# A change to a kernel

A Trainium2 kernel in raw Bass. Each change is traced through the code before it is run; then its result is given, and at the end why.

## The inputs

From the reference program:

~~~python
D_MODEL = 1024
BATCH = 1
SEQ = 512
DEPTH = 2
GRID_W = 64
CTX_LEN = 256
ROPE_THETA = 10000.0
Q_BLOCK = 128
EPS = 1e-6
CHUNK = 128
A_GROUPS = 4
A_GROUP_DIM = D_MODEL // 8
D_A = A_GROUPS * A_GROUP_DIM
B_HEADS = 8
B_KV_HEADS = 2
B_HEAD_DIM = 128
EV_A_END = 2 * D_A
EV_Q_END = EV_A_END + B_HEADS * B_HEAD_DIM
EV_K_END = EV_Q_END + B_KV_HEADS * B_HEAD_DIM
EV_IN = EV_K_END + B_KV_HEADS * B_HEAD_DIM
EV_OUT = D_A + B_HEADS * B_HEAD_DIM
D_C = D_MODEL // 2
CONV_W = 31
MLA_HEADS = 8
MLA_NOPE = 128
MLA_ROPE = 64
MLA_V = 128
Q_LORA = D_MODEL // 2
KV_LORA = D_MODEL // 4
OD_C_END = 2 * D_C
OD_Q_END = OD_C_END + Q_LORA
OD_IN = OD_Q_END + KV_LORA + MLA_ROPE
OD_OUT = D_C + MLA_HEADS * MLA_V
D_FF = 2816
FFN_CONV_W = 3
kernel_name = "hybrid_gmlp_gqa_conformer_mla_convffn_dit"
_drawn_inputs = setup_inputs
def setup_inputs(seed: int = 0) -> dict:
    key = jax.random.key(seed)
    ks = iter(jax.random.split(key, 40))
    ne, no = (DEPTH + 1) // 2, DEPTH // 2
    def nrm(shape, scale):
        return jax.random.normal(next(ks), shape, jnp.float32) * scale
    def gain(shape):
        return 1.0 + nrm(shape, 0.05)
    return dict(
        x=nrm((BATCH, SEQ, D_MODEL), 1.0),
        c=nrm((BATCH, D_MODEL), 1.0),
        ctx=nrm((BATCH, CTX_LEN, D_MODEL), 1.0),
        c_ctx=nrm((D_MODEL,), 1.0),
        mod_w=nrm((DEPTH, D_MODEL, 6 * D_MODEL), 0.5 * D_MODEL ** -0.5),
        mod_b=nrm((DEPTH, 6 * D_MODEL), 0.02),
        norm_g=gain((DEPTH, 4, D_MODEL)),
        ffn_w_in=nrm((DEPTH, D_MODEL, 2 * D_FF), D_MODEL ** -0.5),
        ffn_conv_w=nrm((DEPTH, FFN_CONV_W, D_FF), FFN_CONV_W ** -0.5),
        ffn_conv_b=nrm((DEPTH, D_FF), 0.02),
        ffn_w_out=nrm((DEPTH, D_FF, D_MODEL), D_FF ** -0.5),
        ev_w_in=nrm((ne, D_MODEL, EV_IN), D_MODEL ** -0.5),
        ev_a_ln=jnp.stack([gain((ne, D_A)), nrm((ne, D_A), 0.02)], axis=1),
        ev_w_s=nrm((ne, A_GROUPS, CHUNK, CHUNK), CHUNK ** -0.5),
        ev_b_s=1.0 + nrm((ne, A_GROUPS, CHUNK), 0.1),
        ev_qk_g=gain((ne, 2, B_HEAD_DIM)),
        ev_w_out=nrm((ne, EV_OUT, D_MODEL), EV_OUT ** -0.5),
        od_w_in=nrm((no, D_MODEL, OD_IN), D_MODEL ** -0.5),
        od_conv_w=nrm((no, CONV_W, D_C), CONV_W ** -0.5),
        od_conv_b=nrm((no, D_C), 0.02),
        od_c_ln=jnp.stack([gain((no, D_C)), nrm((no, D_C), 0.02)], axis=1),
        od_g_cq=gain((no, Q_LORA)),
        od_g_ckv=gain((no, KV_LORA)),
        od_w_uq=nrm((no, Q_LORA, MLA_HEADS * (MLA_NOPE + MLA_ROPE)), Q_LORA ** -0.5),
        od_w_ukv=nrm((no, KV_LORA, MLA_HEADS * (MLA_NOPE + MLA_V)), KV_LORA ** -0.5),
        od_w_out=nrm((no, OD_OUT, D_MODEL), OD_OUT ** -0.5),
    )
def setup_inputs(seed=0):
    import zlib
    import numpy as np
    out = dict(_drawn_inputs(seed))
    spreads = {}
    factors = {'ffn_conv_b': 7.616,
     'ev_b_s': 2.799,
     'ev_qk_g': 8.0,
     'od_conv_b': 56.976,
     'od_g_cq': 8.0,
     'od_g_ckv': 6.766,
     'od_conv_w': 3.437,
     'od_c_ln': 4.201}
    for name, (base, spread) in spreads.items():
        noise = np.random.default_rng([zlib.crc32(name.encode()), seed]).standard_normal(out[name].shape)
        drawn = base * np.exp(spread * noise) if base else spread * noise
        out[name] = jnp.asarray(drawn.astype(out[name].dtype))
    for name, factor in factors.items():
        out[name] = (out[name] * factor).astype(out[name].dtype)
    return out
~~~

## The kernel

This version passes the check below. Parts that the changes do not touch are left out, as marked.

~~~python
from contextlib import ExitStack
import numpy as np
import concourse.bass as bass
from concourse import mybir
P = 128
F32 = mybir.dt.float32
F32R = mybir.dt.float32r
ALU = mybir.AluOpType
ACT = mybir.ActivationFunctionType
AX_X = mybir.AxisListType.X
D = 1024
KD = D // P
LAT, CTX = 512, 256
TOK = LAT + CTX
LT, NT = LAT // P, TOK // P
FF = 2816
JF = FF // P
HEADS = 8
SLOT = 2048
EPS = 1e-6
KIB = 1024
# ... lines 22 to 27 left out
UQ0 = OD0 + N_ODZ
UKV0 = UQ0 + N_UQ
ODO0 = UKV0 + N_UKV
# ... lines 31 to 35 left out
def build(nc, x, ctx, cvec, wpack, modw, modb, normg, ffcw, rope_ev, rope_od, qkg, aln, wsT, bs,
          odcw, odcln, gcq, gckv, out):
    es = ExitStack()
    with es:
        BASE = 16 * KIB + 128
        def at(name, off, shape, dt=F32):
            return nc.alloc_sbuf_tensor_at(name, shape, dt, offset=BASE + off)
        def sem(name):
            return es.enter_context(nc.semaphore(name))
        R_X, R_HT, R_A = 0, 24 * KIB, 72 * KIB
        R_RAW, R_WH, R_WL, R_MOD, R_GM, R_C = (138 * KIB, 154 * KIB, 170 * KIB, 186 * KIB, 194 * KIB, 202 * KIB)
# ... lines 47 to 50 left out
        w_hi = [at(f"w_hi{i}", R_WH + i * 8 * KIB, [P, SLOT], F32R) for i in range(2)]
        w_lo = [at(f"w_lo{i}", R_WL + i * 8 * KIB, [P, SLOT], F32R) for i in range(2)]
# ... lines 53 to 64 left out
        ident = const("ident", [P, P])
# ... lines 66 to 82 left out
        rsum = const("rsum", [P, 2])
# ... lines 84 to 90 left out
        cat_ev = at("cat_ev", R_A, [P, 12, TOK])
        cat_od = at("cat_od", R_A, [P, 12, LAT])
# ... lines 93 to 115 left out
        qTh = [at(f"qTh{i}", R_HT + (36 + i) * KIB, [P, P], F32R) for i in range(2)]
        qTl = [at(f"qTl{i}", R_HT + (38 + i) * KIB, [P, P], F32R) for i in range(2)]
# ... lines 118 to 121 left out
        cqh = at("cqh", R_A + 33 * KIB, [P, 4, LAT], F32R)
        cql = at("cql", R_A + 41 * KIB, [P, 4, LAT], F32R)
        zq = at("zq", R_GM, [P, LT, 512])
        zkv = at("zkv", R_MOD, [P, NT, 320])
# ... lines 126 to 138 stand in the diff
        gkv = const("gkv", [P, 2])
        kr2 = at("kr2", R_A + 52 * KIB, [P, NT, P])
        ev_t = [at(f"ev_t{i}", R_A + (8 + 3 * i) * KIB, [P, TOK]) for i in range(2)]
        csd = at("csd", R_A + 49 * KIB, [P, 2, LT, 32])
        rA = at("rA", R_A + 50 * KIB, [P, 256])
        rB = at("rB", R_A + 51 * KIB, [P, 256])
# ... lines 145 to 148 left out
        PS = es.enter_context(nc.psum_tensor("PS", [P, 8, 512], F32))
        MODBANK, SELBANK = 6, 7
        def ps2(b, n):
            return PS[:, b:b + 2, :].rearrange("p a b -> p (a b)")[:, 0:n]
        landed = [sem(f"landed{i}") for i in range(2)]
        wh_ready, wl_ready, w_used = sem("wh_ready"), sem("wl_ready"), sem("w_used")
# ... lines 155 to 175 left out
        def S(stage, what):
            name = {id(NORMS): "pre", id(OUTS): "out"}.get(id(family(stage)), stage)
            if (name, what) not in sems:
                sems[(name, what)] = sem(f"{name}_{what}")
            return sems[(name, what)]
# ... lines 181 to 183 left out
        def barrier(eng):
            k = phase.get(id(eng), 0) + 1
            phase[id(eng)] = k
            eng.drain().then_inc(arrived, 1)
            eng.wait_ge(arrived, 4 * k)
# ... lines 189 to 192 left out
        def round_hi(act, n, i=None, step=2):
            r, more = n % 2, (0 if i is None else i)
            act.wait_ge(landed[r], (more * (step // 2) + (n // 2 + 1)) * 16)
            if n >= 2:
                act.wait_ge(w_used, more * step + (n - 1))
            nc.scalar.activation(w_hi[r][:, :], w_raw[r][:, :], ACT.Copy).then_inc(wh_ready, 1)
        def take_lo(dve, n, i=None, step=2):
            r, more = n % 2, (0 if i is None else i)
            dve.wait_ge(wh_ready, more * step + (n + 1))
            nc.vector.tensor_tensor(w_lo[r][:, :], w_raw[r][:, :], w_hi[r][:, :].bitcast(F32),
                                    ALU.subtract).then_inc(wl_ready, 1)
        def weights(pe, n, i=None, step=2):
            pe.wait_ge(wl_ready, (0 if i is None else i) * step + (n + 1))
        def split_mm(outs, wh, wl, xs, start, stop):
            last = None
            for o, (xh, _) in zip(outs, xs):
                nc.tensor.matmul(o, wh, xh, start=start, stop=False)
            for o, (_, xl) in zip(outs, xs):
                nc.tensor.matmul(o, wh, xl, start=False, stop=False)
            for o, (xh, _) in zip(outs, xs):
                last = nc.tensor.matmul(o, wl, xh, start=False, stop=stop)
            return last
# ... lines 215 to 228 left out
        def token_slot(ns, n, tiles, width, between=lambda step: None):
# ... lines 230 to 241 left out
        def w_load(sp, n, i=None):
            r, more = n % 2, (0 if i is None else i)
            if n >= 2:
                sp.wait_ge(wl_ready, more * 2 + (n - 1))
            src = wpack[n] if i is None else wpack[bass.ds(i * 2 + n, 1)].rearrange("a p c -> (a p) c")
            sp.dma_start(w_raw[r][:, :], src).then_inc(landed[r], 16)
# ... lines 248 to 294 left out
        def power(pool, st, col, done="rstd", count=1):
# ... lines 296 to 372 left out
        def out_pe(pe, st, n0, kt, tiles, before=None):
# ... lines 374 to 423 left out
        def out_act(act, st, n0, kt, tiles, A, n_next, before=None):
# ... lines 425 to 459 left out
        def out_dve(dve, st, n0, kt, tiles, A, layer, which, n_next, before=None):
# ... lines 461 to 552 left out
        def ffn_act(act, st, layer, n0, tok, after):
            def slot(u, i, last=False):
# ... lines 555 to 563 left out
                if tok > LAT:
                    nc.scalar.activation(y[:, LAT:TOK], PS[:, b + 2, 0:256], ACT.Identity, bias=cws[u2][:, 3:4],
                                         scale=cws[u2][:, 1:2])
# ... lines 567 to 577 left out
        def ffn_dve(dve, st, layer, n0, tok, A, q0, after):
# ... lines 579 to 616 left out
            with dve.Fori(0, (JF - 2 - rest) // 2) as i:
                slot(rest, i)
# ... lines 619 to 629 stand in the diff
                if u >= 1:
                    pe.wait_ge(S(st, "qTl"), u)
# ... lines 632 to 649 stand in the diff
                        nc.tensor.matmul(o, qh, KTl[:, h // 4, ks], start=False, stop=False)
                        last = nc.tensor.matmul(o, ql, KTh[:, h // 4, ks], start=False, stop=True)
                last.then_inc(S(st, "s"), 1)
            for u in range(2):
                if not odd:
                    q_transpose(u)
# ... lines 656 to 665 stand in the diff
                last.then_inc(S(st, "ptr"), 1)
                if u + 2 < len(U):
# ... lines 668 to 671 left out
                if u >= 1:
                    pe.wait_ge(S(st, "ocopy"), u)
                for j in range(nk):
                    c = h * P if odd else (h // 4) * P
                    last = nc.tensor.matmul(PS[:, 7, 0:P], V[:, k0 + j, c:c + P], PT[u % 2][:, j * P:(j + 1) * P],
# ... lines 677 to 690 stand in the diff
                    act.wait_ge(S(st, "ptr"), u - len(Pb) + 1)
                act.wait_ge(S(st, "max"), u + 1)
# ... lines 693 to 701 stand in the diff
                    exps(u + 1)
                act.wait_ge(S(st, "ptr"), u + 1)
# ... lines 704 to 714 stand in the diff
                if u >= 2:
# ... lines 716 to 719 left out
                nc.vector.tensor_scalar(m, m, -scale, None, ALU.mult).then_inc(S(st, "max"), 1)
# ... lines 721 to 726 stand in the diff
            def q_low(u):
                if not odd and u < len(U):
                    dve.wait_ge(S(st, "qT"), u + 1)
                    nc.vector.tensor_tensor(qTl[u % 2][:, :], PS[:, 6, 0:P], qTh[u % 2][:, :].bitcast(F32), ALU.subtract)\
                        .then_inc(S(st, "qTl"), 1)
# ... lines 732 to 737 left out
            for u, (h, t, nk, k0) in enumerate(U):
# ... lines 739 to 742 left out
                extra(u)
# ... lines 744 to 749 stand in the diff
            nc.vector.tensor_tensor(x0, x0, cs, ALU.mult)
            nc.vector.tensor_tensor(x1, x1, cs, ALU.mult)
            dve.drain()
            nc.vector.tensor_tensor(x0, x0, tA, ALU.subtract)
            nc.vector.tensor_tensor(x1, x1, tB, ALU.add)
            dve.drain()
        block = es.enter_context(nc.Block())
        CLN = 24
# ... lines 758 to 761 left out
        def _(sp):
# ... lines 763 to 777 left out
            sp.wait_ge(S("eva", "qtr"), len(units(False)))
# ... lines 779 to 781 left out
            for u in range(2, 2 + 4 * MODB):
                w_load(sp, F10 + u + 2)
                if u + 1 < 2 + 4 * MODB:
# ... lines 785 to 790 stand in the diff
            if (NSLOT - n) % 2:
                w_load(sp, NSLOT - 1)
# ... lines 793 to 797 left out
        def _(pool):
# ... lines 799 to 802 left out
            nc.gpsimd.affine_select(out=ident[:, :], in_=ident[:, :], compare_op=ALU.not_equal, fill=1.0,
                                    base=0, pattern=[[-1, P]], channel_multiplier=1).then_inc(S("init", "ident"), 1)
# ... lines 805 to 807 left out
            for qk, s in enumerate(QK_SLOTS):
# ... lines 809 to 824 left out
                pool.drain().then_inc(S("evz", "rope"), 1)
            power(pool, "vln", lnmv[:, :, 1])
            barrier(pool)
# ... lines 828 to 831 left out
            barrier(pool)
            barrier(pool)
            out_pool(pool, "evo", NT)
            prenorm_pool(pool, "pre1", NT)
            out_pool(pool, "ffo0", NT)
# ... lines 837 to 843 stand in the diff
            out_pool(pool, "ffo1", LT)
        @block.scalar
        def _(act):
# ... lines 847 to 857 left out
            nc.scalar.activation(s32[:, :, 0:2], sT[:, :, :], ACT.Copy).then_inc(S("init", "silu"), 1)
# ... lines 859 to 867 left out
            for s in range(N_EVZ):
# ... lines 869 to 888 left out
                if s == 7:
                    act.wait_ge(S("evz", "rope"), len(QK_SLOTS))
                    load_const(act, "aln", alnb[:, :, :], aln)
                if s in (8, 9):
                    act.wait_ge(w_used, EV0 + s + 1)
# ... lines 894 to 898 left out
            barrier(act)
            nc.scalar.activation(Vev[:, :, :], V32[:, :, :], ACT.Copy)
            for g in range(2):
# ... lines 902 to 908 stand in the diff
            prenorm_act(act, "pre1", NT)
# ... lines 910 to 940 left out
            for k in range(6):
                act.wait_ge(S("odn", "aff"), k + 1)
                if k < 4:
                    nc.scalar.activation(cqh[:, k, :], ev_t[k % 2][:, 0:LAT], ACT.Copy).then_inc(S("odn", "hi"), 1)
                else:
                    nc.scalar.activation(ckh[:, k - 4, :], ev_t[k % 2][:, :], ACT.Copy).then_inc(S("odn", "hi"), 1)
# ... lines 947 to 955 stand in the diff
                        act.wait_ge(S("cln", "cent"), j + 1)
                        nc.scalar.activation(sqs[j][:, :], cat_od[:, j, :], ACT.Square).then_inc(S("cln", "sq"), 1)
                if u == CLN + 4:
                    act.wait_ge(S("cln", "var"), 1)
                    nc.scalar.activation(nh_b[:, :], rs_b[:, :], ACT.Sqrt).then_inc(S("cln", "rstd"), 1)
                if u == CLN + 7:
                    for j in range(4):
# ... lines 963 to 969 stand in the diff
            prenorm_act(act, "pre3", LT)
# ... lines 971 to 975 left out
        def _(pe):
# ... lines 977 to 987 left out
            for s in range(N_EVZ):
# ... lines 989 to 1000 left out
                (feature_slot(s, n, TOK, between) if s >= 8 else token_slot(s, n, NT, 256, between)).then_inc(w_used, 1)
            barrier(pe)
# ... lines 1003 to 1007 left out
            for g in range(2):
                if g:
                    pe.wait_ge(S("gate", "kTl"), g)
                for t in range(NT):
                    last = nc.tensor.transpose(ps2(6, TOK)[:, t * P:(t + 1) * P], Kt[:, t, g * P:(g + 1) * P],
# ... lines 1013 to 1019 stand in the diff
            out_pe(pe, "ffo0", F20, JF, NT, "ff0")
            for s in range(N_ODZ):
# ... lines 1022 to 1031 left out
                last.then_inc(w_used, 1)
            pe.wait_ge(S("odz", "evac"), 8)
            pe.wait_ge(S("odq", "xn"), 1)
            for k in range(4):
                for t in range(LT):
                    last = nc.tensor.transpose(PS[:, 4 + k, t * P:(t + 1) * P], zq[:, t, k * P:(k + 1) * P], ident[:, :])
                last.then_inc(S("odn", "tr"), 1)
            pe.wait_ge(S("odkv", "xn"), 1)
            def key_transposes(k):
                if k == 4:
                    pe.wait_ge(S("odn", "aff"), 2)
                elif k == 5:
                    pe.wait_ge(S("odn", "aff"), 4)
                else:
                    pe.wait_ge(S("odn", "aff"), 5)
                for t in range(NT):
                    src = zkv[:, t, (k - 4) * P:(k - 3) * P] if k < 6 else kr2[:, t, :]
                    last = nc.tensor.transpose(ps2(4 + 2 * (k % 2), TOK)[:, t * P:(t + 1) * P], src, ident[:, :])
                last.then_inc(S("odn", "tr"), 1)
# ... lines 1051 to 1062 stand in the diff
                        last = split_mm([PS[:, h % 4, :]], w_hi[n % 2][:, cols], w_lo[n % 2][:, cols],
                                        [(cqh[:, k, :], cql[:, k, :])], k == 0, k == 3)
# ... lines 1065 to 1101 stand in the diff
                    for k in range(2):
                        wc, tc = slice(k * 1024 + 512, k * 1024 + 1024), slice(t * P, (t + 1) * P)
                        nc.tensor.matmul(o, ckh[:, k, tc], w_hi[n % 2][:, wc], start=k == 0, stop=False)
# ... lines 1105 to 1118 stand in the diff
                    for j in range(4):
                        last = nc.tensor.matmul(PS[:, 6, :], ones[:, :], cat_od[:, j, :], start=j == 0, stop=j == 3)
                    last.then_inc(S("cln", "sum"), 1)
                if u == CLN + 2:
                    for j in range(4):
# ... lines 1124 to 1130 stand in the diff
            out_pe(pe, "ffo1", F21, JF, LT, "ff1")
        @block.vector
        def _(dve):
            nc.vector.memset(s32[:, :, :], 0.0).then_inc(S("init", "zero"), 1)
            dve.wait_ge(S("init", "ident"), 1)
# ... lines 1136 to 1164 left out
            for s in range(N_EVZ):
# ... lines 1166 to 1190 left out
                if s < 6:
                    dve.wait_ge(w_used, EV0 + s + 1)
                    for i in range(3):
                        dst = (Kt if s == 0 else V32)[:, 2 * i:2 * i + 2, :] if s < 2 else \
# ... lines 1195 to 1210 left out
            barrier(dve)
# ... lines 1212 to 1218 left out
            for g in range(2):
                dve.wait_ge(S("gate", "kT"), g + 1)
# ... lines 1221 to 1227 stand in the diff
            const_ready(dve, "late", 5)
            def parts_0_1(st, kt, tiles, A):
# ... lines 1230 to 1235 left out
            def conv_taps(n):
                for tap in range(done[0], min(done[0] + n, 31)):
                    for j in range(4):
                        g, w = G[:, j, tap:tap + LAT], ccw[:, j, tap:tap + 1]
                        if tap == 0:
                            nc.vector.tensor_scalar(cat_od[:, j, :], g, w, ccw[:, j, 31:32], ALU.mult, ALU.add)
                        else:
                            nc.vector.scalar_tensor_tensor(out=cat_od[:, j, :], in0=g, scalar=w, in1=cat_od[:, j, :],
                                                           op0=ALU.mult, op1=ALU.add)
                    dve.drain()
                done[0] = min(done[0] + n, 31)
# ... lines 1247 to 1281 left out
            for t in range(LT):
                kr = zkv[:, t, 256:320].rearrange("p (i two) -> p i two", two=2)
# ... lines 1284 to 1289 left out
            def scaled(k):
# ... lines 1291 to 1295 left out
                src = PS[:, 4 + k, :] if k < 4 else ps2(4 + 2 * (k % 2), TOK)
                nc.vector.tensor_scalar(ev_t[k % 2][:, 0:w], src, g, None, ALU.mult).then_inc(S("odn", "aff"), 1)
            def low(k):
                w = LAT if k < 4 else TOK
                dve.wait_ge(S("odn", "hi"), k + 1)
                hi, lo = (cqh[:, k, :], cql[:, k, :]) if k < 4 else (ckh[:, k - 4, :], ckl[:, k - 4, :])
                nc.vector.tensor_tensor(lo, ev_t[k % 2][:, 0:w], hi.bitcast(F32), ALU.subtract)\
                    .then_inc(S("odn", "lo"), 1)
                dve.wait_ge(S("odn", "lo"), k + 1)
# ... lines 1305 to 1314 left out
            take_lo(dve, UQ0 + 1)
# ... lines 1316 to 1362 stand in the diff
                    dve.drain().then_inc(S("cln", "conv"), 1)
                if u == CLN + 1:
                    dve.wait_ge(S("cln", "sum"), 1)
                    nc.vector.tensor_scalar(mu[:, :], PS[:, 6, :], 1.0 / 512, None, ALU.mult)
                    dve.drain()
                    for j in range(4):
                        nc.vector.tensor_tensor(cat_od[:, j, :], cat_od[:, j, :], mu[:, :], ALU.subtract)\
                            .then_inc(S("cln", "cent"), 1)
                if u == CLN + 3:
                    dve.wait_ge(S("cln", "sum2"), 1)
                    nc.vector.tensor_scalar(mu[:, :], PS[:, 6, :], 1.0 / 512, EPS, ALU.mult, ALU.add)
                    dve.drain()
                    nc.vector.reciprocal(rs_b[:, :], mu[:, :]).then_inc(S("cln", "var"), 1)
                if u == CLN + 5:
                    dve.wait_ge(S("cln", "rstd"), 1)
                    nc.vector.tensor_tensor(rs_b[:, :], nh_b[:, :], nh_b[:, :], ALU.mult)
                    dve.drain()
                    nc.vector.tensor_tensor(rs_b[:, :], rs_b[:, :], mu[:, :], ALU.mult)
                    dve.drain()
                    nc.vector.tensor_scalar(rs_b[:, :], rs_b[:, :], -0.5, 1.5, ALU.mult, ALU.add)
                    dve.drain()
                    nc.vector.tensor_tensor(rs_b[:, :], rs_b[:, :], nh_b[:, :], ALU.mult)
                    dve.drain()
                if u == CLN + 6:
# ... lines 1387 to 1393 stand in the diff
            ffn_dve(dve, "ff1", 1, F11, LAT, A_ff_lat, None, lambda: parts_0_1("ffo1", JF, LT, A_ff_lat))
# ... lines 1395 to 1399 left out
    for cols in groups:
# ... lines 1401 to 1413 left out
def _k_cols(w, cols):
    kt = w.shape[0] // P
    return w[:, cols].reshape(kt, P, len(cols)).transpose(1, 0, 2).reshape(P, SLOT)
# ... lines 1417 to 1424 left out
def kernel(x, c, ctx, c_ctx, mod_w, mod_b, norm_g, ffn_w_in, ffn_conv_w, ffn_conv_b, ffn_w_out,
# ... lines 1426 to 1429 left out
    def cols(a):
# ... lines 1431 to 1437 left out
    slots = _slots_in(ev, [r(2048, 2304), r(2304, 2560)] + [r(1024 + 256 * i, 1280 + 256 * i) for i in range(4)]
                      + [r(512, 768), r(768, 1024), r(0, 256), r(256, 512)])
    slots += _slots_out(np.asarray(ev_w_out[0]))
    def ffn(layer):
        w = np.asarray(ffn_w_in[layer])
        return _slots_in(w, [np.concatenate([r(P * j, P * j + P), r(FF + P * j, FF + P * j + P)]) for j in range(JF)]) \
            + _slots_out(np.asarray(ffn_w_out[layer]))
    slots += ffn(0)
# ... lines 1446 to 1453 stand in the diff
    slots += _slots_out(np.asarray(od_w_out[0]))
# ... lines 1455 to 1475 left out
~~~

## The check

Each version is built for the chip and then run in the instruction-level simulator with its race detector on. The run must end, and the outputs must be finite and agree with the reference within bounds. A version can fail by a data race, a semaphore race, a deadlock, NaN or inf, wrong values, a read of memory that it has not written, or a refusal by the build. The simulator fills memory that was never written with NaN and refuses most reads of bytes that still belong to an earlier tile. The race detector takes semaphore waits and drains, with what follows from them, as order. Queue order serves between TensorE's matmuls and transposes, except in the row-tile case below; on another engine it does not order a compute instruction's write after an earlier compute instruction's read, whatever the distance. It also counts as data races, when nothing orders them, two engines on one PSUM bank and 32-partition quadrant, reads included; two matmuls from different row tiles of one tiling mode into one bank and quadrant; and two Pool instructions in which different Q7 cores both read or both write the same 16 partitions, the cores being counted from each operand's start partition. A wait on an engine's compute instruction covers its earlier compute instructions. Most reads of SBUF or PSUM bytes last written under another tensor's name are refused, padding included.

## Change 1, to the kernel above

~~~diff
--- before.py
+++ after.py
@@ -126,13 +126,20 @@
         ckh = at("ckh", R_GM, [P, 2, TOK], F32R)
         ckl = at("ckl", R_A + 57 * KIB, [P, 2, TOK], F32R)
         KRT = at("KRT", R_A + 63 * KIB, [P, TOK])
+        KRl = at("KRl", R_A + 63 * KIB, [P, TOK], F32R)
+        R_RAW1 = R_RAW + (UKV0 + 1) % 2 * 8 * KIB
+        KRh = [at("KRh0", R_GM + 6 * KIB, [P, 512], F32R), at("KRh1", R_RAW1 + 6 * KIB, [P, 256], F32R)]
         Vod = at("Vod", R_A + 33 * KIB, [P, NT, 1024])
         QTn = at("QTn", R_HT, [P, HEADS, LAT])
-        QRT = at("QRT", R_HT + 16 * KIB, [P, 4, LAT])
-        KTn = at("KTn", R_HT + 24 * KIB, [P, HEADS, TOK])
+        QS = [at("QS0", R_HT + 16 * KIB, [P, 4, LAT], F32R), at("QS1", R_X + 16 * KIB, [P, 4, LAT], F32R)]
+        KNh = at("KNh", R_HT + 24 * KIB, [P, 4, TOK], F32R)
+        KNl = at("KNl", R_HT + 36 * KIB, [P, 4, TOK], F32R)
         QR = at("QR", R_MOD, [P, LT, 512])
+        QRD = at("QRD", R_HT + 24 * KIB, [P, LT, HEADS, P])
         Pod = [at(f"Pod{i}", R_MOD + 3 * i * KIB, [P, TOK]) for i in range(2)]
-        PTo = [at(f"PTo{i}", R_GM + 3 * i * KIB, [P, TOK]) for i in range(2)]
+        qNh = [at(f"qNh{i}", R_MOD + (12 + i) * 512, [P, P], F32R) for i in range(2)]
+        qNl = [at(f"qNl{i}", R_MOD + (14 + i) * 512, [P, P], F32R) for i in range(2)]
+        PTo = [at(f"PTo{i}", R_RAW1 + 3 * i * KIB, [P, TOK]) for i in range(2)]
         ccw = const("ccw", [P, 4, 32])
         ccln = const("ccln", [P, 4, 2])
         gq = const("gq", [P, 4])
@@ -619,11 +626,12 @@
                 slot(rest + 1, i)
             slot(JF - 2, None)
             slot(JF - 1, None, True)
-        def units(odd):
-            lat = [(h, t, NT, 0) for h in range(HEADS) for t in range(LT)]
-            return lat if odd else lat + [(h, t, 2, LT) for h in range(HEADS) for t in range(LT, NT)]
-        def attn_pe(pe, st, odd, extra=lambda u: None):
-            U = units(odd)
+        def units(odd, half=None):
+            if odd:
+                return [(h, t, NT, 0) for h in range(4 * half, 4 * half + 4) for t in range(LT)]
+            return [(h, t, NT, 0) for h in range(HEADS) for t in range(LT)] + \
+                [(h, t, 2, LT) for h in range(HEADS) for t in range(LT, NT)]
+        def attn_pe(pe, st, odd, U, lead=lambda: None, extra=lambda u: None):
             PT, Pb, V = (PTo, Pod, Vod) if odd else (PTe, Pe, Vev)
             def q_transpose(u):
                 h, t, nk, k0 = U[u]
@@ -632,18 +640,25 @@
                 nc.tensor.transpose(PS[:, 6, 0:P], Zq[:, t, h * P:(h + 1) * P], ident[:, :]).then_inc(S(st, "qtr"), 1)
             def scores(u):
                 h, t, nk, k0 = U[u]
-                if not odd:
-                    pe.wait_ge(S(st, "qTl"), u + 1)
+                pe.wait_ge(S(st, "qTl"), u + 1)
+                if odd and t == 0:
+                    pe.wait_ge(S("odk", "k"), h + 1)
+                    pe.wait_ge(S("odu", "qs"), (h + 4) % HEADS + 1)
+                if odd and u < 2:
+                    pe.wait_ge(S("odk", "k"), h // 4 * 4 + 3 + u)
                 if u >= 2:
                     pe.wait_ge(S(st, "exp"), u - 1)
                 for a, e in (((0, 512), (512, 768)) if nk == NT else ((0, 256),)):
                     ks = slice(k0 * P + a, k0 * P + e)
                     o = PS[:, 2 * (u % 2) + a // 512, 0:e - a]
                     if odd:
-                        qs = slice(t * P, (t + 1) * P)
-                        r = slice(64 * (h % 2), 64 * (h % 2) + 64)
-                        nc.tensor.matmul(o, QTn[:, h, qs], KTn[:, h, ks], start=True, stop=False)
-                        last = nc.tensor.matmul(o, QRT[r, h // 2, qs], KRT[r, ks], start=False, stop=True)
+                        qh, ql = qNh[u % 2][:, :], qNl[u % 2][:, :]
+                        qr = QS[h // 4][:, h % 4, t * P:(t + 1) * P]
+                        nc.tensor.matmul(o, qh, KNh[:, h % 4, ks], start=True, stop=False)
+                        nc.tensor.matmul(o, qh, KNl[:, h % 4, ks], start=False, stop=False)
+                        nc.tensor.matmul(o, ql, KNh[:, h % 4, ks], start=False, stop=False)
+                        nc.tensor.matmul(o, qr, KRh[a // 512][:, :], start=False, stop=False)
+                        last = nc.tensor.matmul(o, qr, KRl[:, ks], start=False, stop=True)
                     else:
                         qh, ql = qTh[u % 2][:, :], qTl[u % 2][:, :]
                         nc.tensor.matmul(o, qh, KTh[:, h // 4, ks], start=True, stop=False)
@@ -656,10 +671,13 @@
                 scores(u)
             if not odd:
                 q_transpose(2)
+            lead()
             for u, (h, t, nk, k0) in enumerate(U):
                 pe.wait_ge(S(st, "p"), u + 1)
                 if u >= 1:
                     pe.wait_ge(S(st, "pT"), u)
+                elif odd:
+                    pe.wait_ge(S("odk", "v"), NT * (h // 4 + 1))
                 for j in range(nk):
                     last = nc.tensor.transpose(ps2(4, TOK)[:, j * P:(j + 1) * P], Pb[u % len(Pb)][:, j * P:(j + 1) * P],
                                                ident[:, :])
@@ -677,14 +695,18 @@
                                             start=j == 0, stop=j == nk - 1)
                 last.then_inc(S(st, "o"), 1)
                 extra(u)
-        def attn_act(act, st, odd, scale, extra=lambda u: None):
-            U = units(odd)
+        def attn_act(act, st, odd, U, scale, extra=lambda u: None):
             PT, Pb = (PTo, Pod) if odd else (PTe, Pe)
             def q_copy(u):
-                act.wait_ge(S(st, "qtr"), u + 1)
+                h, t, nk, k0 = U[u]
+                if not odd:
+                    act.wait_ge(S(st, "qtr"), u + 1)
+                elif t == 0:
+                    act.wait_ge(S("odu", "q"), h + 1)
                 if u >= 2:
                     act.wait_ge(S(st, "s"), u - 1)
-                nc.scalar.activation(qTh[u % 2][:, :], PS[:, 6, 0:P], ACT.Copy).then_inc(S(st, "qT"), 1)
+                dst, src = (qNh, QTn[:, h, t * P:(t + 1) * P]) if odd else (qTh, PS[:, 6, 0:P])
+                nc.scalar.activation(dst[u % 2][:, :], src, ACT.Copy).then_inc(S(st, "qT"), 1)
             def exps(u):
                 nk = U[u][2]
                 if u >= len(Pb):
@@ -693,9 +715,8 @@
                 nc.scalar.activation(Pb[u % len(Pb)][:, 0:nk * P], ps2(2 * (u % 2), nk * P), ACT.Exp,
                                      bias=rmax[:, u % 2:u % 2 + 1], scale=scale,
                                      accum_out=rsum[:, u % 2:u % 2 + 1]).then_inc(S(st, "exp"), 1)
-            if not odd:
-                for u in range(3):
-                    q_copy(u)
+            for u in range(3):
+                q_copy(u)
             exps(0)
             for u, (h, t, nk, k0) in enumerate(U):
                 if u + 1 < len(U):
@@ -704,11 +725,10 @@
                 if u >= 2:
                     act.wait_ge(S(st, "o"), u - 1)
                 nc.scalar.activation(PT[u % 2][:, 0:nk * P], ps2(4, nk * P), ACT.Copy).then_inc(S(st, "pT"), 1)
-                if u + 3 < len(U) and not odd:
+                if u + 3 < len(U):
                     q_copy(u + 3)
                 extra(u)
-        def attn_dve(dve, st, odd, scale, cat, extra):
-            U = units(odd)
+        def attn_dve(dve, st, odd, U, scale, cat, extra):
             Pb = Pod if odd else Pe
             def maxima(u):
                 dve.wait_ge(S(st, "s"), u + 1)
@@ -721,6 +741,9 @@
             def normalise(u):
                 dve.wait_ge(S(st, "exp"), u + 1)
                 sm, pr = rsum[:, u % 2:u % 2 + 1], Pb[u % len(Pb)][:, 0:U[u][2] * P]
+                if odd:
+                    nc.vector.reciprocal(sm, sm).then_inc(S(st, "rs"), 1)
+                    return
                 nc.vector.reciprocal(sm, sm)
                 dve.drain()
                 nc.vector.tensor_scalar(pr, pr, sm, None, ALU.mult).then_inc(S(st, "p"), 1)
@@ -744,6 +767,20 @@
                 q_low(u + 3)
                 dve.wait_ge(S(st, "o"), u + 1)
                 nc.vector.tensor_copy(cat[:, 4 + h, t * P:(t + 1) * P], PS[:, 7, 0:P]).then_inc(S(st, "ocopy"), 1)
+        def attn_pool(pool, st, U):
+            def q_low(u):
+                h, t, nk, k0 = U[u]
+                pool.wait_ge(S(st, "qT"), u + 1)
+                nc.gpsimd.tensor_tensor(qNl[u % 2][:, :], QTn[:, h, t * P:(t + 1) * P], qNh[u % 2][:, :].bitcast(F32),
+                                        ALU.subtract).then_inc(S(st, "qTl"), 1)
+            for u in range(2):
+                q_low(u)
+            for u in range(len(U)):
+                pool.wait_ge(S(st, "rs"), u + 1)
+                nc.gpsimd.tensor_scalar(Pod[u % 2][:, :], Pod[u % 2][:, :], rsum[:, u % 2:u % 2 + 1], None, ALU.mult)\
+                    .then_inc(S(st, "p"), 1)
+                if u + 2 < len(U):
+                    q_low(u + 2)
         def rotate(dve, x0, x1, cs, sn, tA, tB):
             nc.vector.tensor_tensor(tA, x1, sn, ALU.mult)
             nc.vector.tensor_tensor(tB, x0, sn, ALU.mult)
@@ -785,6 +822,12 @@
                     m_load(sp, q + 2 * (u - 1), 2)
                     m_load(sp, q + 2 * (u - 1) + 1, 2)
             n = F10 + 4 + 4 * MODB
+            assert (ODO0 + 1 - n) % 2 == 0
+            with sp.Fori(0, (ODO0 + 1 - n) // 2) as i:
+                for u in range(2):
+                    w_load(sp, n + u, i)
+            sp.wait_ge(S("odb", "o"), len(units(True, 1)))
+            n = ODO0 + 1
             with sp.Fori(0, (NSLOT - n) // 2) as i:
                 for u in range(2):
                     w_load(sp, n + u, i)
@@ -837,7 +880,18 @@
             prenorm_pool(pool, "pre2", NT)
             power(pool, "odq", rstd[:, 0:LT])
             power(pool, "odkv", rstd[:, 16:16 + NT])
-            barrier(pool)
+            for t in range(LT):
+                pool.wait_ge(S("odu", "rope"), t + 1)
+                nc.gpsimd.tensor_copy(QRD[:, t, :, :].rearrange("p h (d c) -> p h d c", d=2),
+                                      QR[:, t, :].rearrange("p (h c) -> p h c", c=64).unsqueeze(2)
+                                      .to_broadcast([P, HEADS, 2, 64])).then_inc(S("odu", "dup"), 1)
+            pool.wait_ge(S("odk", "krhi"), 1)
+            for i, (a, e) in enumerate(((0, 512), (512, TOK))):
+                nc.gpsimd.tensor_tensor(KRl[0:64, a:e], KRT[0:64, a:e], KRh[i][0:64, :].bitcast(F32), ALU.subtract)
+            nc.gpsimd.memset(KRl[64:P, :].bitcast(F32), 0.0)
+            pool.drain().then_inc(S("odk", "kr"), 1)
+            for half, st in enumerate(("oda", "odb")):
+                attn_pool(pool, st, units(True, half))
             barrier(pool)
             out_pool(pool, "odo", LT)
             prenorm_pool(pool, "pre3", LT)
@@ -902,7 +956,7 @@
                 act.wait_ge(S("gate", "ktr"), g + 1)
                 nc.scalar.activation(KTh[:, g, :], ps2(6, TOK), ACT.Copy).then_inc(S("gate", "kT"), 1)
             barrier(act)
-            attn_act(act, "eva", False, P ** -0.5)
+            attn_act(act, "eva", False, units(False), P ** -0.5)
             barrier(act)
             square = out_act(act, "evo", EVO0, 12, NT, cat_ev, F10)
             out_then_norm_act(act, square, "evo", "pre1", NT)
@@ -947,9 +1001,25 @@
                 if k == 3:
                     round_hi(act, UQ0 + 1)
             round_hi(act, UQ0 + 2)
-            for n in range(UKV0, UKV0 + 3):
-                round_hi(act, n)
-            barrier(act)
+            act.wait_ge(S("odn", "krt"), 1)
+            for p in range(HEADS):
+                h = (p + 4) % HEADS
+                if p == 4:
+                    round_hi(act, UKV0)
+                    round_hi(act, UKV0 + 1)
+                act.wait_ge(S("odu", "rtr"), p + 1)
+                nc.scalar.activation(QS[h // 4][:, h % 4, :], PS[:, 4 + p % 4, :], ACT.Copy).then_inc(S("odu", "qshi"), 1)
+            def keys_hi(q):
+                act.wait_ge(S("odk", "kmm"), q + 1)
+                nc.scalar.activation(KNh[:, q % 4, :], ps2(2 * (q % 2), TOK), ACT.Copy).then_inc(S("odk", "khi"), 1)
+            for q in range(4):
+                keys_hi(q)
+            act.wait_ge(wl_ready, UKV0 + 2)
+            nc.scalar.activation(KRh[0][:, :], KRT[:, 0:512], ACT.Copy)
+            nc.scalar.activation(KRh[1][:, :], KRT[:, 512:TOK], ACT.Copy).then_inc(S("odk", "krhi"), 1)
+            def next_weights(u):
+                if u == 0:
+                    round_hi(act, ODO0)
             def channel_norm(u):
                 if u == CLN + 1:
                     for j in range(4):
@@ -963,7 +1033,11 @@
                         act.wait_ge(S("cln", "nrm"), j + 1)
                         nc.scalar.activation(cat_od[:, j, :], cat_od[:, j, :], ACT.Silu, bias=ccln[:, j, 1:2],
                                              scale=ccln[:, j, 0:1])
-            attn_act(act, "oda", True, 192 ** -0.5, channel_norm)
+            attn_act(act, "oda", True, units(True, 0), 192 ** -0.5, next_weights)
+            act.wait_ge(S("oda", "o"), 16)
+            for q in range(4, HEADS):
+                keys_hi(q)
+            attn_act(act, "odb", True, units(True, 1), 192 ** -0.5, lambda u: channel_norm(u + 16))
             barrier(act)
             square = out_act(act, "odo", ODO0, 12, LT, cat_od, F11)
             out_then_norm_act(act, square, "odo", "pre3", LT)
@@ -1013,7 +1087,7 @@
                                                ident[:, :])
                 last.then_inc(S("gate", "ktr"), 1)
             barrier(pe)
-            attn_pe(pe, "eva", False)
+            attn_pe(pe, "eva", False, units(False))
             barrier(pe)
             out_pe(pe, "evo", EVO0, 12, NT)
             ffn_pe(pe, "ff0", F10, TOK, MODB * KD, "pre1")
@@ -1051,12 +1125,35 @@
             key_transposes(4)
             key_transposes(5)
             pe.wait_ge(S("odn", "lo"), 4)
+            n = UQ0
+            weights(pe, n)
+            for t in range(LT):
+                for k in range(4):
+                    wc, tc = slice(k * 512, k * 512 + 512), slice(t * P, (t + 1) * P)
+                    nc.tensor.matmul(PS[:, t, :], cqh[:, k, tc], w_hi[n % 2][:, wc], start=k == 0, stop=False)
+                    nc.tensor.matmul(PS[:, t, :], cqh[:, k, tc], w_lo[n % 2][:, wc], start=False, stop=False)
+                    last = nc.tensor.matmul(PS[:, t, :], cql[:, k, tc], w_hi[n % 2][:, wc], start=False, stop=k == 3)
+                last.then_inc(S("odu", "rmm"), 1)
+            pe.drain().then_inc(w_used, 1)
+            def rope_transposes(p0):
+                pe.wait_ge(S("odu", "dup"), LT)
+                pe.wait_ge(S("odn", "krt"), 1)
+                pe.wait_ge(S("odn", "lo"), 6)
+                for p in range(p0, p0 + 4):
+                    if p >= 4:
+                        pe.wait_ge(S("odu", "qs"), p - 3)
+                    for t in range(LT):
+                        last = nc.tensor.transpose(PS[:, 4 + p % 4, t * P:(t + 1) * P], QRD[:, t, (p + 4) % HEADS, :],
+                                                   ident[:, :])
+                    last.then_inc(S("odu", "rtr"), 1)
             for s in range(2):
-                n = UQ0 + s
+                n = UQ0 + 1 + s
                 weights(pe, n)
                 for hh in range(4):
                     h = 4 * s + hh
-                    if h >= 4:
+                    if h < 4:
+                        pe.wait_ge(S("odu", "qr"), h + 1)
+                    else:
                         pe.wait_ge(S("odu", "q"), h - 3)
                     for k in range(4):
                         cols = slice(k * 512 + hh * P, k * 512 + (hh + 1) * P)
@@ -1065,37 +1162,26 @@
                     last.then_inc(S("odu", "qmm"), 1)
                     if h == 1:
                         key_transposes(6)
+                    if h == 5:
+                        rope_transposes(0)
                 pe.drain().then_inc(w_used, 1)
-            n = UQ0 + 2
-            weights(pe, n)
-            pe.wait_ge(S("odn", "krt"), 1)
-            for t in range(LT):
-                for k in range(4):
-                    wc, tc = slice(k * 512, k * 512 + 512), slice(t * P, (t + 1) * P)
-                    nc.tensor.matmul(PS[:, 4 + t, :], cqh[:, k, tc], w_hi[n % 2][:, wc], start=k == 0, stop=False)
-                    nc.tensor.matmul(PS[:, 4 + t, :], cqh[:, k, tc], w_lo[n % 2][:, wc], start=False, stop=False)
-                    last = nc.tensor.matmul(PS[:, 4 + t, :], cql[:, k, tc], w_hi[n % 2][:, wc], start=False, stop=k == 3)
-                last.then_inc(S("odu", "rmm"), 1)
-            pe.drain().then_inc(w_used, 1)
-            pe.wait_ge(S("odu", "q"), HEADS)
-            for s in range(2):
+            rope_transposes(4)
+            def keys(q):
+                n, hh, b = UKV0 + q // 4, q % 4, 2 * (q % 2)
+                if q >= 2:
+                    pe.wait_ge(S("odk", "k"), q - 1)
+                for k in range(2):
+                    cols = slice(k * 1024 + hh * P, k * 1024 + (hh + 1) * P)
+                    last = split_mm([PS[:, b, :], PS[:, b + 1, 0:256]], w_hi[n % 2][:, cols], w_lo[n % 2][:, cols],
+                                    [(ckh[:, k, 0:LAT], ckl[:, k, 0:LAT]), (ckh[:, k, LAT:TOK], ckl[:, k, LAT:TOK])],
+                                    k == 0, k == 1)
+                last.then_inc(S("odk", "kmm"), 1)
+            def values(s, tiles):
                 n = UKV0 + s
-                weights(pe, n)
-                for hh in range(4):
-                    q = 4 * s + hh
-                    if q >= 2:
-                        pe.wait_ge(S("odk", "k"), q - 1)
-                    b = 2 * (q % 2)
-                    for k in range(2):
-                        cols = slice(k * 1024 + hh * P, k * 1024 + (hh + 1) * P)
-                        last = split_mm([PS[:, b, :], PS[:, b + 1, 0:256]], w_hi[n % 2][:, cols], w_lo[n % 2][:, cols],
-                                        [(ckh[:, k, 0:LAT], ckl[:, k, 0:LAT]), (ckh[:, k, LAT:TOK], ckl[:, k, LAT:TOK])],
-                                        k == 0, k == 1)
-                    last.then_inc(S("odk", "kmm"), 1)
-                for t in range(NT):
+                for t in tiles:
                     q = NT * s + t
                     if q < 4:
-                        pe.wait_ge(S("odu", "qr"), q + 1)
+                        pe.wait_ge(S("odu", "qs"), q + 5)
                     if q >= 4:
                         pe.wait_ge(S("odk", "v"), q - 3)
                     o = PS[:, 4 + q % 4, :]
@@ -1105,14 +1191,20 @@
                         nc.tensor.matmul(o, ckh[:, k, tc], w_lo[n % 2][:, wc], start=False, stop=False)
                         last = nc.tensor.matmul(o, ckl[:, k, tc], w_hi[n % 2][:, wc], start=False, stop=k == 1)
                     last.then_inc(S("odk", "vmm"), 1)
-                pe.drain().then_inc(w_used, 1)
-            pe.wait_ge(S("odu", "rope"), LT)
-            pe.wait_ge(S("odk", "k"), HEADS)
-            for p in range(4):
-                for t in range(LT):
-                    last = nc.tensor.transpose(PS[:, p, t * P:(t + 1) * P], QR[:, t, p * P:(p + 1) * P], ident[:, :])
-                last.then_inc(S("odu", "rtr"), 1)
-            barrier(pe)
+                if tiles[-1] == NT - 1:
+                    pe.drain().then_inc(w_used, 1)
+            pe.wait_ge(S("odu", "q"), HEADS)
+            weights(pe, UKV0)
+            pe.wait_ge(S("odn", "lo"), 6)
+            for q in range(4):
+                keys(q)
+            values(0, (0, 1, 2))
+            pe.wait_ge(S("odk", "kr"), 1)
+            pe.wait_ge(S("odu", "qs"), HEADS)
+            def next_key(u):
+                if u == 14:
+                    weights(pe, UKV0 + 1)
+                    keys(4)
             def channel_sums(u):
                 if u == CLN:
                     pe.wait_ge(S("cln", "conv"), 1)
@@ -1124,7 +1216,12 @@
                         pe.wait_ge(S("cln", "sq"), j + 1)
                         last = nc.tensor.matmul(PS[:, 6, :], ones[:, :], sqs[j][:, :], start=j == 0, stop=j == 3)
                     last.then_inc(S("cln", "sum2"), 1)
-            attn_pe(pe, "oda", True, channel_sums)
+            attn_pe(pe, "oda", True, units(True, 0), lambda: values(0, (3, 4, 5)), next_key)
+            for q in range(5, HEADS):
+                keys(q)
+            pe.wait_ge(S("oda", "ocopy"), 16)
+            values(1, (0, 1, 2))
+            attn_pe(pe, "odb", True, units(True, 1), lambda: values(1, (3, 4, 5)), lambda u: channel_sums(u + 16))
             barrier(pe)
             out_pe(pe, "odo", ODO0, 12, LT)
             ffn_pe(pe, "ff1", F11, LAT, None, "pre3")
@@ -1221,7 +1318,7 @@
                 nc.vector.tensor_tensor(KTl[:, g, :], ps2(6, TOK), KTh[:, g, :].bitcast(F32), ALU.subtract)\
                     .then_inc(S("gate", "kTl"), 1)
             barrier(dve)
-            attn_dve(dve, "eva", False, P ** -0.5, cat_ev, lambda u: None)
+            attn_dve(dve, "eva", False, units(False), P ** -0.5, cat_ev, lambda u: None)
             barrier(dve)
             tail = out_dve(dve, "evo", EVO0, 12, NT, cat_ev, 0, 0, F10)
             out_then_norm_dve(dve, tail, "pre1", 0, 1, NT)
@@ -1316,47 +1413,55 @@
             scaled(5)
             low(4)
             low(5)
-            for h in range(2):
+            for t in range(LT):
+                dve.wait_ge(S("odu", "rmm"), t + 1)
+                nc.vector.tensor_copy(QR[:, t, :], PS[:, t, :]).then_inc(S("odu", "qr"), 1)
+            dve.drain()
+            for h in range(HEADS):
+                if h == 4:
+                    take_lo(dve, UQ0 + 2)
+                if h == 2:
+                    dve.wait_ge(S("odn", "tr"), 7)
+                    nc.vector.tensor_copy(KRT[:, :], ps2(4, TOK)).then_inc(S("odn", "krt"), 1)
+                if h < LT:
+                    t = h
+                    zz = QR[:, t, :].rearrange("p (h i two) -> p h i two", i=32, two=2)
+                    rotate(dve, zz[:, :, :, 0], zz[:, :, :, 1], csd[:, 0, t, :].unsqueeze(1).to_broadcast([P, 8, 32]),
+                           csd[:, 1, t, :].unsqueeze(1).to_broadcast([P, 8, 32]),
+                           rA[:, :].rearrange("p (h i) -> p h i", i=32), rB[:, :].rearrange("p (h i) -> p h i", i=32))
+                    dve.drain().then_inc(S("odu", "rope"), 1)
+                if h in (4, 5, 6):
+                    conv_taps(1)
                 dve.wait_ge(S("odu", "qmm"), h + 1)
                 nc.vector.tensor_copy(QTn[:, h, :], PS[:, h % 4, :]).then_inc(S("odu", "q"), 1)
-            dve.wait_ge(S("odn", "tr"), 7)
-            nc.vector.tensor_copy(KRT[:, :], ps2(4, TOK)).then_inc(S("odn", "krt"), 1)
-            for h in range(2, HEADS):
-                conv_taps(1)
-                if h == 4:
-                    take_lo(dve, UQ0 + 2)
-                dve.wait_ge(S("odu", "qmm"), h + 1)
-                nc.vector.tensor_copy(QTn[:, h, :], PS[:, h % 4, :]).then_inc(S("odu", "q"), 1)
+            def rope_lo(p):
+                h = (p + 4) % HEADS
+                dve.wait_ge(S("odu", "qshi"), p + 1)
+                qs = QS[h // 4][64:P, h % 4, :]
+                nc.vector.tensor_tensor(qs, PS[64:P, 4 + p % 4, :], qs.bitcast(F32), ALU.subtract)                    .then_inc(S("odu", "qs"), 1)
+            for p in range(4):
+                rope_lo(p)
             take_lo(dve, UKV0)
-            for t in range(LT):
-                dve.wait_ge(S("odu", "rmm"), t + 1)
-                nc.vector.tensor_copy(QR[:, t, :], PS[:, 4 + t, :]).then_inc(S("odu", "qr"), 1)
-            dve.drain()
-            for s in range(2):
-                take_lo(dve, UKV0 + s + 1)
-                for hh in range(4):
-                    q = 4 * s + hh
-                    dve.wait_ge(S("odk", "kmm"), q + 1)
-                    nc.vector.tensor_copy(KTn[:, q, :], ps2(2 * (q % 2), TOK)).then_inc(S("odk", "k"), 1)
-                    if q in (0, 1, 2, 3):
-                        zz = QR[:, q, :].rearrange("p (h i two) -> p h i two", i=32, two=2)
-                        rotate(dve, zz[:, :, :, 0], zz[:, :, :, 1], csd[:, 0, q, :].unsqueeze(1).to_broadcast([P, 8, 32]),
-                               csd[:, 1, q, :].unsqueeze(1).to_broadcast([P, 8, 32]),
-                               rA[:, :].rearrange("p (h i) -> p h i", i=32), rB[:, :].rearrange("p (h i) -> p h i", i=32))
-                        dve.drain().then_inc(S("odu", "rope"), 1)
-                    elif q == 6:
-                        conv_taps(1)
-                for t in range(NT):
+            take_lo(dve, UKV0 + 1)
+            for p in range(4, HEADS):
+                rope_lo(p)
+            def keys_lo(q):
+                dve.wait_ge(S("odk", "khi"), q + 1)
+                nc.vector.tensor_tensor(KNl[:, q % 4, :], ps2(2 * (q % 2), TOK), KNh[:, q % 4, :].bitcast(F32), ALU.subtract)\
+                    .then_inc(S("odk", "k"), 1)
+            def values_out(s, tiles):
+                for t in tiles:
                     q = NT * s + t
                     dve.wait_ge(S("odk", "vmm"), q + 1)
                     nc.vector.tensor_copy(Vod[:, t, 512 * s:512 * s + 512], PS[:, 4 + q % 4, :])\
                         .then_inc(S("odk", "v"), 1)
-            for p in range(4):
-                dve.wait_ge(S("odu", "rtr"), p + 1)
-                nc.vector.tensor_copy(QRT[:, p, :], PS[:, p, :])
-            barrier(dve)
+            for q in range(4):
+                keys_lo(q)
+            values_out(0, range(NT))
             def conv_and_norm(u):
-                if u < CLN and u * 3 % 5 < 3:
+                if u == 1:
+                    take_lo(dve, ODO0)
+                if u < CLN and u * 3 % 4 < 3:
                     conv_taps(1)
                 if u == CLN:
                     assert done[0] == 31
@@ -1387,7 +1492,11 @@
                     for j in range(4):
                         nc.vector.tensor_tensor(cat_od[:, j, :], cat_od[:, j, :], rs_b[:, :], ALU.mult)\
                             .then_inc(S("cln", "nrm"), 1)
-            attn_dve(dve, "oda", True, 192 ** -0.5, cat_od, conv_and_norm)
+            attn_dve(dve, "oda", True, units(True, 0), 192 ** -0.5, cat_od, conv_and_norm)
+            for q in range(4, HEADS):
+                keys_lo(q)
+            values_out(1, range(NT))
+            attn_dve(dve, "odb", True, units(True, 1), 192 ** -0.5, cat_od, lambda u: conv_and_norm(u + 16))
             barrier(dve)
             tail = out_dve(dve, "odo", ODO0, 12, LT, cat_od, 1, 0, F11)
             out_then_norm_dve(dve, tail, "pre3", 1, 1, LT)
@@ -1446,8 +1555,8 @@
     slots += _slots_in(od, [np.concatenate([r(P * j, P * j + P), r(512 + P * j, 512 + P * j + P)]) for j in range(4)]
                        + [r(1024, 1280), r(1280, 1536), r(1536, 1696), r(1696, 1856)])
     uq, ukv = np.asarray(od_w_uq[0]), np.asarray(od_w_ukv[0])
+    slots += [_k_cols(uq, np.concatenate([r(192 * h + P, 192 * h + 192) for h in range(HEADS)]))]
     slots += [_k_cols(uq, np.concatenate([r(192 * h, 192 * h + P) for h in range(4 * s, 4 * s + 4)])) for s in range(2)]
-    slots += [_k_cols(uq, np.concatenate([r(192 * h + P, 192 * h + 192) for h in range(HEADS)]))]
     slots += [_k_cols(ukv, np.concatenate([r(256 * h, 256 * h + P) for h in range(4 * s, 4 * s + 4)]
                                           + [r(256 * h + P, 256 * h + 256) for h in range(4 * s, 4 * s + 4)]))
               for s in range(2)]
~~~

### Trace

1. The diff, in order.
- Buffers: KRl shares KRT's bytes. KRh0 is at R_GM+6K, KRh1 and PTo are in raw slot (UKV0+1)%2, QS0 is at R_HT+16K and QS1 at R_X+16K. KNh/KNl sit at R_HT+24K/+36K, QRD at R_HT+24K, qNh/qNl at R_MOD+6K to 8K.
- `units` takes a half; attention runs twice ("oda", "odb").
- `attn_pe`: five F32R matmuls per score region, plus `lead`. `attn_act`: `q_copy` also when odd. `attn_dve`: only the reciprocal when odd, inc "rs". New `attn_pool`.
- SP: loads through ODO0, waits odb "o", then goes on.
- Pool: duplicates QR into QRD, builds KRl. ACT, PE and DVE bodies reordered; one barrier dropped on each.
- Host: rope slot moves to UQ0.

2. Bytes. QTn ends at R_HT+16K, QS0 at +24K, KNh at +36K, KNl at +48K = R_A. QRD takes 4·8·128·4 = 16K, over KNh and part of KNl. QR takes 8K of R_MOD; Pod takes 6K, then four 512-byte tiles reach 8K. ckh takes 6K and KRh0 2K of R_GM. PTo takes 6K and KRh1 1K of an 8K raw slot. Vod covers R_A+33K..57K, ckl ..63K, KRT ..66K = R_RAW. All sums are exact fits.

3. Does KNh overwrite QRD too early? `keys_hi` waits "kmm"; PE issues `keys(0)` after both `rope_transposes`, and a wait on an engine's compute instruction covers its earlier compute instructions. Closed. QRD itself is written after "rope", which DVE raises after PE's "rmm"; the hT reads precede that.

4. QR over zkv: DVE writes QR after `scaled(5)`, which follows the transpose of k=5; kr2 was built before `scaled(4)`, as `key_transposes(6)` relies on "aff" 5. The later transpose reads kr2, not zkv.

5. Rope and q banks. UQ0 fills banks 0..3; head h<4 waits "qr" h+1, h>=4 waits "q" h-3. `key_transposes(6)` uses banks 4,5; `rope_transposes(0)` waits "krt" 1 and "lo" 6, so `scaled(5)` on banks 6,7 is over. For p=4..7, `qs >= p-3` frees the same bank. In `rope_lo`, DVE waits "qshi", so ACT and DVE do not meet on a bank. The operands start at partition 64 with one PSUM input, which the Trainium skill permits for VectorE.

6. Could that stretch deadlock? PE after h=5 waits "dup" 4; Pool needs "rope" 4, which DVE raises at h=3 needing "qmm" 3. DVE at h=2 needs "tr" 7, issued after PE's h=1. DVE at h=4 takes UQ0+2, whose `round_hi` needs the rope slot's `w_used`. ACT at p=4 rounds UKV0 and UKV0+1, needing `w_used` = UKV0, reached after h=7. DVE's two `take_lo` calls follow `rope_lo(3)`, which needs only p<4 from ACT. No cycle.

7. Is the rope product right? kr2 was already 128 wide and the old code read KRT at rows 64..127, so both halves hold k. QS holds q high in rows 0..63 and q low in 64..127. KRh holds k high in both; KRl has k low above and zeros below. Sum: qh·kh + ql·kh + qh·kl. Head h stands at p=(h+4)%8 and scores waits that count plus one.

8. KRl in place: Pool reads KRT[0:64,0:512] and writes the same bytes as KRl; the next piece reads only 512:768, still KRT's. ACT's reads end with "krhi". The memset covers rows 64..127, so PE reads only KRl-written bytes after "kr".

9. Key and value banks. `keys(q)` alternates 0,1 and 2,3 with "k" >= q-1; `scores(u<2)` waits 3+u, or 7+u in the second half, matching q=2,3 and 6,7. Value q uses bank 4+q%4: q=0..3 wait "qs" 5..8; q=4,5 wait "v" 1,2. PE's u=0 transposes wait "v" 6 or 12, covering banks 4, 5 and 7. At u=14 `keys(4)` rewrites banks 0,1 after "p" 15, hence after exp(14). `values(1,...)` follows "ocopy" 16.

10. Half change. ACT waits oda "o" 16 before KNh, Pod, PTo and qNh are rewritten; DVE's `keys_lo` waits "khi". DVE sits in `values_out(1, range(6))` until vmm 12, issued in odb's lead after scores(0),(1), which need "k" 8, already raised, and Pool's qTl, fed by ACT's qT. No cycle.

11. Pool in attention. u=0: rs 1, p 1, then q_low(2) waits qT 3; `q_copy(2)` waits s 1. PE's scores(2) waits qTl 3. Middle: q_copy(u+2) waits s >= u+1, so qNh and qNl are free of scores(u). Last: u=14,15 skip q_low. rsum is rewritten by exp(u+2) only after "ptr" u+1, beyond Pool's p(u). Operands are SBUF only, as GPSIMD requires.

12. Weights. KRh1 and PTo are written after `wl_ready` UKV0+2, so raw slot UKV0+1 is consumed. ODO0 goes to the other slot; ODO0+1 waits odb "o" 16 = len(units(True,1)), past every KRh1 and PTo read. ODO0 is rounded at u=0 and needs `w_used` UKV0+1, given by the lead's drain.

13. Does `assert (ODO0 + 1 - n) % 2 == 0` hold? ODO0+1-F10 = 22 + (slots of F20) + 8 + 3 + 2 + 1, less an even number: it holds if F20 takes an even count. Eleven dense slots would break it; 512-column slots of four k tiles padded to 12 would keep it. `_slots_out` is left out, so this stays open.

14. Conv taps: before, 6+1+14 = 21 in these places; now h=4,5,6 give 3 and u<24 with u%4 != 1 gives 18, again 21. The assertion on 31 keeps its sum.

15. The places of sqs, mu, rs_b and nh_b are left out, so their distance from QS1 at R_X+16K cannot be shown.

16. Weighing: no fault follows from the printed lines. The riskiest new access is the raw slot lent to PTo and KRh1, closed by `sp.wait_ge(S("odb", "o"), ...)` and `act.wait_ge(wl_ready, UKV0 + 2)`. What remains is the unseen slot parity and scratch offsets. The forecast is a pass.

Verdict before the run: it passes the check (chance of passing: 73 in 100).

### Result

The version passed the check.

## Why change 1 passed

A near version failed with a data race:

~~~text
PsumBankConflict: PSUM bank conflict (core 0): PE WRITE(PS) and the earlier DVE READ(PS) both use PSUM bank 0, partitions 0-31, and nothing orders them: the earlier instruction is DVE instruction #1038 and engine PE is only synchronized with DVE instructions through #1037.
Prior Instruction I-12797 : DVE TensorTensor wait:S[odk_khi]>=3 out=[dt.float32r@KNl_153_set+1536:[[3072, 128], [1, 768]]] in=[dt.float32@PS_set:[[4096, 128], [1, 768]], dt.float32@KNh_152_set+1536:[[3072, 128], [1, 768]]] op=AluOpType.subtract  update:S[odk_k]++1
[cut]
~~~

From that version to this one:

~~~diff
--- before.py
+++ after.py
@@ -645,4 +645,6 @@
                     pe.wait_ge(S("odk", "k"), h + 1)
                     pe.wait_ge(S("odu", "qs"), (h + 4) % HEADS + 1)
+                if odd and u < 2:
+                    pe.wait_ge(S("odk", "k"), h // 4 * 4 + 3 + u)
                 if u >= 2:
                     pe.wait_ge(S(st, "exp"), u - 1)
~~~

The easiest place to break is the handover of banks 0 to 3 from key projection to scores, now that no barrier stands between. `keys(q)` and `keys_lo(q)` use the pair starting at bank `2 * (q % 2)`; `scores(u)` uses the pair starting at `2 * (u % 2)`. DVE's last reads there are q=2 (banks 0,1) and q=3 (banks 2,3). The passing code waits for `h // 4 * 4 + 3 + u`: "k" 3 and 4 in the first half, 7 and 8 in the second.

The near version lacks only that wait. Its first score needed "k" 1, and the newest earlier wait, in `keys(3)`, needed "k" 2. The message fits: its DVE subtract waits `odk_khi` >= 3 and writes KNl at +1536 = 2·768, so it is `keys_lo(2)`, and PE was synchronised only through the preceding DVE instruction. The PE write is not named; it is likely the first matmul of `scores(0)`.

The rule, from the check and the Trainium skill's PSUM page: two engines on one bank and quadrant need an order, reads included. The skill says the chip does not arbitrate such a meeting and raises an error. The near version on a chip: not run.

The trace in hindsight. The forecast was right. Step 9 decided it: "`scores(u<2)` waits 3+u, or 7+u in the second half, matching q=2,3 and 6,7" is the very line the near version lacked. Step 16 ranked the lent raw slot as riskiest instead; the near failure lay in step 9's wait.

One false step: step 2, "All sums are exact fits". The raw slot holds 6 KiB of PTo and 1 KiB of KRh1, 7 of 8 KiB, so 1 KiB is spare; nothing overlaps.

Recounted and true: 21 conv taps both ways (6+1+14 and 3+18).

Steps 13 and 15 rested on left-out lines. The pass settles that the assertion holds and that the checker found no unordered overlap with QS1.

To carry over. When a barrier between two users of the same PSUM banks is removed, find the last evacuating read of each bank and check that the next writer's waits, with what follows from them, cover that read, not merely the data it consumes.
